# A change to a kernel

A Trainium2 kernel in Tile. Each change is traced through the code before it is run; then its result is given, and at the end why.

## The inputs

From the reference program:

~~~python
D_MODEL = 1024
BATCH = 1
SEQ = 256
DEPTH = 2
GRID_W = 64
CTX_LEN = 256
MIX = 256
N_BRANCH = 4
RET_HEADS = 4
RET_HEAD_DIM = MIX // RET_HEADS
CHUNK = 128
POOL_WINDOWS = (2, 4, 8, 16)
POOL_GROUP = MIX // len(POOL_WINDOWS)
FFT_GROUPS = 4
FFT_GROUP_DIM = MIX // FFT_GROUPS
D_FF = -(-8 * D_MODEL // (3 * 256)) * 256
IN_WIDTH = 9 * MIX + N_BRANCH * D_MODEL
ROPE_BASE = 10000.0
EPS = 1e-6
kernel_name = 'hybrid_retention_conv_fourier_pool_dit_block'
_drawn_inputs = setup_inputs
def setup_inputs(seed: int = 0) -> dict:
    key = jax.random.key(seed)
    ks = jax.random.split(key, 16)
    nrm = lambda k, shape, s: jax.random.normal(k, shape, jnp.float32) * s
    base_decay = jnp.asarray(np.log(2.0 ** (5 + np.arange(RET_HEADS)) - 1.0).astype(np.float32))
    return {
        'x': nrm(ks[0], (BATCH, SEQ, D_MODEL), 1.0),
        'c': nrm(ks[1], (BATCH, D_MODEL), 1.0),
        'ctx': nrm(ks[2], (BATCH, CTX_LEN, D_MODEL), 1.0),
        'c_ctx': nrm(ks[3], (D_MODEL,), 1.0),
        'w_mod': nrm(ks[4], (DEPTH, D_MODEL, 6 * D_MODEL), 0.5 * D_MODEL ** -0.5),
        'b_mod': nrm(ks[5], (DEPTH, 6 * D_MODEL), 0.02),
        'norm_g': 1.0 + nrm(ks[6], (DEPTH, 4, D_MODEL), 0.02),
        'w_in': nrm(ks[7], (DEPTH, D_MODEL, IN_WIDTH), D_MODEL ** -0.5),
        'ret_decay': base_decay[None, None, :] + nrm(ks[8], (DEPTH, 2, RET_HEADS), 0.1),
        'conv_w': nrm(ks[9], (DEPTH, 3, MIX), 3 ** -0.5),
        'pool_w': nrm(ks[10], (DEPTH, len(POOL_WINDOWS), POOL_GROUP, POOL_GROUP), POOL_GROUP ** -0.5),
        'pool_scale': 1.0 + nrm(ks[11], (DEPTH, MIX), 0.02),
        'w_branch': nrm(ks[12], (DEPTH, N_BRANCH, MIX, D_MODEL), MIX ** -0.5),
        'w_o': nrm(ks[13], (DEPTH, D_MODEL, D_MODEL), D_MODEL ** -0.5),
        'ffn_w_up': nrm(ks[14], (DEPTH, D_MODEL, 2 * D_FF), D_MODEL ** -0.5),
        'ffn_w_down': nrm(ks[15], (DEPTH, D_FF, D_MODEL), D_FF ** -0.5),
    }
def setup_inputs(seed=0):
    import zlib
    import numpy as np
    out = dict(_drawn_inputs(seed))
    spreads = {}
    factors = {}
    for name, (base, spread) in spreads.items():
        noise = np.random.default_rng([zlib.crc32(name.encode()), seed]).standard_normal(out[name].shape)
        drawn = base * np.exp(spread * noise) if base else spread * noise
        out[name] = __import__('jax').numpy.asarray(drawn.astype(out[name].dtype))
    for name, factor in factors.items():
        out[name] = (out[name] * factor).astype(out[name].dtype)
    return out
~~~

## The kernel

This version passes the check below. Parts that the changes do not touch are left out, as marked.

~~~python
from contextlib import ExitStack
from functools import partial
import concourse.bass as bass
import concourse.tile as tile
from concourse import mybir
from concourse._compat import with_exitstack
F32 = mybir.dt.float32
F32R = mybir.dt.float32r
BF16 = mybir.dt.bfloat16
AF = mybir.ActivationFunctionType
ALU = mybir.AluOpType
AX = mybir.AxisListType
PSUM = bass.MemoryType.PSUM
DRAM = bass.MemoryType.DRAM
P = 128
D = 1024
KC = D // P
SEQ = 256
MIX = 256
HEADS = 4
DH = 64
NBR = 4
DFF = 2816
NF = DFF // P
DEPTH = 2
EPS = 1e-6
LOG2E = 1.4426950408889634
VROW = 528
PIECE = 33
MOD_ORDER = (0, 2, 1, 3, 6, 8, 7, 9, 4, 5, 10, 11)
Q, K, V, G, BG, CG, XV, FU, PU, GATE = 0, 2, 4, 6, 8, 10, 12, 14, 16, 18
KEEP = 4
class Block:
    def __init__(self, src, name, n=1024, split=True):
        self.src, self.name, self.n, self.split = src, name, n, split
        self.raw = self.hi = self.lo = None
        self.done = False
class Step:
    def __init__(self, blocks, fn, free=None, tick=True):
        self.blocks, self.fn, self.tick = blocks, fn, tick
        self.free = blocks if free is None else free
class Weights:
    RAW, RING, AHEAD = 3, 4, 2
    def __init__(self, nc, raw, ring, blocks):
        self.nc, self.rawp, self.ring = nc, raw, ring
        self.blocks = blocks
        self.rung = [b for b in blocks if b.split]
        n = 0
        for i, b in enumerate(blocks):
            b.at, b.nth = i, n
            n += b.split
        self.loaded = self.cut = 0
        self.ahead, self.upto = self.AHEAD, 0
    def _load(self):
        b = self.blocks[self.loaded]
        old = self.blocks[self.loaded - self.RAW] if self.loaded >= self.RAW else None
        if old is not None and not (old.hi is not None if old.split else old.done):
            return False
        b.raw = self.rawp.tile([P, 1280], F32, tag="raw", name=f"raw_{b.name}")[:, : b.n]
        self.nc.sync.dma_start(b.raw, b.src)
        self.loaded += 1
        return True
    def _split(self):
        b = self.blocks[self.cut]
        if b.split:
            if b.nth >= self.RING and not self.rung[b.nth - self.RING].done:
                return False
            b.hi = self.ring.tile([P, 1280], F32R, tag="hi", name=f"hi_{b.name}")[:, : b.n]
            b.lo = self.ring.tile([P, 1280], F32R, tag="lo", name=f"lo_{b.name}")[:, : b.n]
            self.nc.scalar.activation(b.hi, b.raw, AF.Copy)
            self.nc.vector.tensor_tensor(b.lo, b.raw, b.hi.bitcast(F32), op=ALU.subtract)
        self.cut += 1
        return True
    def _due(self, upto):
        b = self.blocks[self.cut]
        return not b.split or b.nth <= self.blocks[upto].nth + self.ahead
    def pump(self, blocks):
        upto = self.upto = max([self.upto] + [b.at for b in blocks])
        more = True
        while more:
            more = False
            while self.loaded < len(self.blocks) and self._load():
                more = True
            while self.cut < self.loaded and self._due(upto) and self._split():
                more = True
        assert not blocks or self.cut > upto, (self.cut, upto)
@with_exitstack
def kernel_body(ctx: ExitStack, tc: tile.TileContext, a: dict, out: bass.AP):
    ctx.enter_context(tc.manual_schedule())
    nc = tc.nc
    def pool(name, bufs=1, stack=ctx, **kw):
        return stack.enter_context(tc.tile_pool(name=name, bufs=bufs, reuse_waits="tile", **kw))
    cst = pool("cst")
    dram = pool("scr", space=DRAM)
    sm = pool("sm", 4)
    md = pool("md")
    hp = pool("hp")
    rawp = pool("rawp", Weights.RAW)
    ring = pool("ring", Weights.RING)
    ps_a = pool("ps_a", 4, space=PSUM)
    ps_b = pool("ps_b", 3, space=PSUM)
    ps_m = pool("ps_m", 1, space=PSUM)
    banks = {"a": ps_a, "b": ps_b, "m": ps_m}
    def bank(tag, name, shape=None):
        t = banks[tag].tile([P, 512], F32, tag=tag, name=name)
        return t if shape is None else cut(t, shape)
    def cut(t, shape):
        n = 1
        for x in shape:
            n *= x
        t = t[:, :n]
        if len(shape) == 2:
            t = t.rearrange("p (a b) -> p a b", b=shape[1])
        if len(shape) == 3:
            t = t.rearrange("p (a b c) -> p a b c", b=shape[1], c=shape[2])
        return t
    def load(pl, shape, src, name, eng=None, **kw):
        t = pl.tile(shape, F32, name=name, **kw)
        (eng or nc.sync).dma_start(t, src)
        return t
    def split(hi, lo, src):
        nc.scalar.activation(hi, src, AF.Copy)
        nc.vector.tensor_tensor(lo, src, hi.bitcast(F32), op=ALU.subtract)
    def mm3(ps, st, mv, first, last):
        nc.tensor.matmul(ps, lhsT=st[0], rhs=mv[0], start=first, stop=False)
        nc.tensor.matmul(ps, lhsT=st[0], rhs=mv[1], start=False, stop=False)
        nc.tensor.matmul(ps, lhsT=st[1], rhs=mv[0], start=False, stop=last)
    sides = []
    def tick(n=2):
        for g in sides[:n]:
            sides.remove(g)
            if next(g, "end") != "end":
                sides.append(g)
# ... lines 134 to 137 left out
    mhalf = cst.tile([P, 4], F32, name="mhalf")
    nc.vector.memset(mhalf, -0.5)
    two = cst.tile([P, 2 * PIECE], F32, name="two")
    nc.vector.memset(two, 2.0)
    cs = cst.tile([P, KC, 32], F32, name="cs")
    nc.vector.memset(cs, 0.0)
    csig = cst.tile([P, 2, KC], F32, name="csig")
    nc.scalar.activation(csig, cin, AF.Sigmoid)
    nc.vector.tensor_tensor(cs[:, :, 0:2].rearrange("p k s -> p s k"), cin, csig, op=ALU.mult)
    bcol = load(cst, [P, DEPTH, 4, KC], a["b_col"], "bcol", nc.scalar)
    gcol = load(cst, [P, DEPTH, 2, KC], a["g_col"], "gcol", nc.scalar)
    chan = load(cst, [P, DEPTH, 2, 4], a["chan"], "chan", nc.scalar)
    bsel = load(cst, [P, 2], a["c_bsel"], "bsel", nc.scalar)
    rd = load(cst, [P, 18], a["ret"], "rd", nc.scalar)
    e12 = load(cst, [P, 2, 2 * PIECE], a["c_e12"], "e12", nc.scalar)
    kexp = load(cst, [P, 2, 2], a["c_kexp"], "kexp", nc.scalar)
    mods = {}
    gscr = dram.tile([DEPTH, P, 512], F32, name="gscr")
    def mod_mm(l, g, k, half, raw):
        if (l, g) not in mods:
            mods[l, g] = bank("m", f"modps{l}{g}")
        ps = mods[l, g]
        for j in range(2):
            q = 2 * half + j
            nc.tensor.matmul(
                ps[32 * q : 32 * q + 32, :],
                lhsT=cs[:, k, :],
                rhs=raw[:, j * 512 : (j + 1) * 512],
                start=(k == 0),
                stop=(k == KC - 1),
            )
    def mod_tiles(l, g):
        return [cst.tile([P, 2, KC], F32, name=f"{n}{l}{g}") for n in ("am", "sh")]
    def mod_cols(l, g, half, tiles, rows):
        pt = bank("b", f"modt{l}{g}{half}", [4, 64])
        hs = slice(64 * half, 64 * half + 64)
        for cb in range(4):
            nc.tensor.transpose(pt[:, cb, :], rows[hs, cb * P : (cb + 1) * P], ident[hs, hs])
        am, sh = tiles
        ks = slice(4 * half, 4 * half + 4)
        for s in range(2):
            b = [bcol[:, l, 2 * g + kind, ks] for kind in range(2)]
            nc.vector.tensor_tensor(sh[:, s, ks], pt[:, :, s], b[0], op=ALU.add)
            nc.vector.tensor_tensor(am[:, s, ks], pt[:, :, 32 + s], b[1], op=ALU.add)
            nc.vector.scalar_tensor_tensor(
                am[:, s, ks], am[:, s, ks], 1.0, gcol[:, l, g, ks], op0=ALU.add, op1=ALU.mult
            )
    def mod_end(l, g):
        if g < 2:
            rows = md.tile([P, 512], F32, tag="rows", name="modrows")
            nc.scalar.activation(rows, mods[l, g], AF.Copy)
            yield
            tiles = mod_tiles(l, g)
            for half in range(2):
                mod_cols(l, g, half, tiles, rows)
            mods[l, g] = tiles
        else:
            rows = load(md, [P, 512], a["b_row"][l], "brow", tag="rows")
            gain = load(md, [P, 512], a["g_row"][l], "gain", tag="gain")
            nc.vector.tensor_tensor(rows, mods[l, g], rows, op=ALU.add)
            nc.vector.tensor_tensor(rows, rows, gain, op=ALU.mult)
            nc.sync.dma_start(gscr[l], rows)
            yield
    def mod_steps(l, g):
        res = []
        for k in range(KC):
            bl = [Block(a["w_mod"][l, g, k, h], f"mod{l}{g}{k}{h}", split=False) for h in range(2)]
            def fn(k=k, bl=bl):
                for h in range(2):
                    mod_mm(l, g, k, h, bl[h].raw)
                if k == KC - 1:
                    sides.append(mod_end(l, g))
            res.append(Step(bl, fn, tick=False))
        return res
    def gate_row(pl, l, which, s):
        t = pl.tile([P, 2, 512], F32, tag="grow", name=f"grow{l}{which}{s}", bufs=2)
        row = gscr[l, 64 * which + s : 64 * which + s + 1, :]
        nc.sync.dma_start(t, bass.AP(row.tensor, row.offset, [[0, P], [32 * 512, 2], [1, 512]]))
        return t.rearrange("p a b -> p (a b)")
    vscr = [dram.tile([DEPTH * HEADS, VROW], F32, name=f"vscr{i}") for i in range(2)]
    kdec = cst.tile([P, DEPTH, 2, 2, HEADS], F32, name="kdec")
    def decays():
        n = 18
        t = lambda name: cst.tile([P, n], F32, name=name)
        neg, mag, e, den, s, s2, pol, lg = (t(x) for x in ("dneg", "dmag", "de", "dden", "ds", "ds2", "dpol", "dlg"))
        nc.vector.tensor_scalar(neg, rd, -1.0, None, op0=ALU.mult)
# ... lines 224 to 238 left out
        y = cst.tile([P, 2 * PIECE], F32, name="dy")
        nc.vector.tensor_scalar(y, e12[:, 0, :], lg[:, 0:1], None, op0=ALU.mult)
        nc.vector.scalar_tensor_tensor(y, e12[:, 1, :], lg[:, 1:2], y, op0=ALU.mult, op1=ALU.add)
        ky = cst.tile([P, DEPTH, 2, 2, HEADS], F32, name="dky")
        for l in range(DEPTH):
            for jt in range(2):
                for d in range(2):
# ... lines 246 to 249 left out
        v = cst.tile([P, 2 * PIECE], F32, name="dv")
# ... lines 251 to 260 left out
    def square(src, acc):
        junk = sm.tile([P, 512], BF16, tag="junk", name="junk", bufs=1)
        nc.scalar.activation(junk, src, AF.Square, scale=1.0 / 32.0, accum_out=acc)
    def rstd2(ss):
        ms = sm.tile([P, 1], F32, tag="ms", name="ms")
        nc.vector.tensor_scalar(ms, ss[:, 0:1], ss[:, 1:2], EPS, op0=ALU.add, op1=ALU.add)
        r = sm.tile([P, 1], F32, tag="rs", name="rs")
        nc.gpsimd.tensor_tensor(r, ms, mhalf[:, 0:1], op=ALU.pow)
        return r
    def pair(name):
        return sm.tile([P, 2], F32, tag="ss", name=name, bufs=6)
    halves = [slice(0, 512), slice(512, 1024)]
    def modulate(todo, s, am, sh, h):
        sl = slice(s * SEQ, (s + 1) * SEQ)
        fs = []
        for n, (k, src) in enumerate(todo):
            f = sm.tile([P, SEQ], F32, tag="hf", name="hf", bufs=4)
            sc, b = am[:, s, k : k + 1], sh[:, s, k : k + 1]
            if n % 4 == 1:
                nc.scalar.activation(f, src, AF.Identity, scale=sc, bias=b)
            else:
                nc.vector.tensor_scalar(f, src, sc, b, op0=ALU.mult, op1=ALU.add)
            fs.append(f)
        for (k, _), f in zip(todo, fs):
            split(h[0][k][:, sl], h[1][k][:, sl], f)
    def new_h(T, name):
        return [
            [hp.tile([P, T], F32R, tag=f"h{x}{k}", name=f"{name}{x}{k}") for k in range(KC)]
            for x in ("hi", "lo")
        ]
    xs = {}
    right = {}
    class Chain:
        def __init__(self, l, which, s, acc, ptag, hnext):
            self.l, self.which, self.s, self.acc, self.ptag, self.hnext = l, which, s, acc, ptag, hnext
            self.ts = (2 * s, 2 * s + 1)
            self.last = l == DEPTH - 1 and which == 1
            self.prod, self.rs, self.grow = {}, {}, None
        def load(self):
            self.grow = gate_row(right["g"], self.l, self.which, self.s)
        def one(self, t):
            acc = self.acc[t]
            self.prod[t] = right["g"].tile([P, 1024], F32, tag="big", name=f"prod{t}")
            ss = pair("ss")
            for n in range(2):
                square(acc[n], ss[:, n : n + 1])
                nc.vector.tensor_tensor(self.prod[t][:, halves[n]], acc[n], self.grow[:, halves[n]], op=ALU.mult)
            self.rs[t] = rstd2(ss)
# ... lines 309 to 321 left out
        def three(self, t):
            if not self.last:
                nc.vector.tensor_scalar(self.prod[t], xs[t], self.rs[t][:, 0:1], None, op0=ALU.mult)
        def turn(self, k0):
            l, which, s = self.l, self.which, self.s
            am, sh = mods[l, 1] if which == 0 else mods[l + 1, 0]
            todo = []
            for k in (k0, k0 + 1):
                pt = bank(self.ptag, f"xt{l}{which}{s}{k}")[:, :SEQ]
                for i, t in enumerate(self.ts):
                    nc.tensor.transpose(
                        pt[:, i * P : (i + 1) * P], self.prod[t][:, k * P : (k + 1) * P], ident
                    )
                todo.append((k, pt))
            modulate(todo, s, am, sh, self.hnext())
        def norms(self, ts):
            return [partial(f, t) for f in (self.one, self.two, self.three) for t in ts]
        def turns(self):
            return [partial(self.turn, k0) for k0 in range(0, KC, 2)]
    def staged(fns, wait=0):
        for _ in range(wait):
            yield
        for f in fns:
            f()
            yield
    ACC = {0: "aa", 1: "aa", 2: "bb", 3: "bm"}
    def doer(steps):
        def do(*fns):
            steps.append(Step([], lambda: [f() for f in fns], tick=False))
        return do
    def tail(steps, bl, fn, nt, chains, eager, before=None):
# ... lines 353 to 361 left out
        for ts in passes:
            for k in range(n, len(bl)):
                b = bl[k]
                for t in ts:
                    st = Step([b] if t == 0 else [], partial(fn, b, k, (t,)), tick=nt == 4)
                    st.free = [b] if t == nt - 1 else []
                    steps.append(st)
# ... lines 369 to 371 left out
            else:
                todo = c.norms(ts) + (c.turns() if ts[-1] % 2 else [])
                do(lambda todo=todo: sides.append(staged(todo)))
    def mixer(l, h, hnext, ctx_in=None):
        T = 512 if l == 0 else 256
        NS = T // SEQ
        NT = T // P
        ptag = ["b"]
        outer, early, late = ExitStack(), ExitStack(), ExitStack()
        P_ = {}
        steps = []
        def rt(tag, shape, name, bufs=1):
            n = 1
            for x in shape:
                n *= x
            return cut(P_["t"].tile([P, n], F32, tag=tag, name=name, bufs=bufs), shape)
        def ot(shape, name):
            return cut(P_["o"].tile([P, T + 32], F32, tag="o", name=name), shape)
        br, fix = [], {}
        vt = []
        do, at = doer(steps), partial
        def begin():
            bp = pool(f"br{l}", stack=outer)
            P_["m"] = pool(f"mg{l}", 2, stack=outer)
            P_["t"] = pool(f"rt{l}", stack=early)
            P_["o"] = pool(f"op{l}", 5 if l == 0 else 4, stack=early)
            for i in range(NBR):
                br.append([[bp.tile([P, T], F32R, name=f"br{l}{i}{c}{x}") for c in range(2)] for x in range(2)])
            t = P_["t"]
            vt.extend(rt(f"v{s}", [2, HEADS, DH], f"v{l}{s}") for s in range(2))
            fix["kt"] = rt("kt", [2, MIX], f"kt{l}")
            fix["pw"] = t.tile([P, 2, P], F32, name=f"pw{l}")
            nc.vector.memset(fix["pw"], 0.0)
        def fixed():
            t = P_["t"]
            fix["rope"] = load(t, [P, 2, SEQ], a["c_rope"], f"rope{l}")
            fix["inv"] = load(t, [P, 2, SEQ], a["c_inv"], f"inv{l}")
            fix["fcs"] = load(t, [P, 2 * P], a["c_fd"], f"fcs{l}")
            fix["fcn"] = load(t, [P, 2, 2, SEQ], a["c_fn"], f"fcn{l}")
            for c in range(2):
                for j in range(2):
                    b = slice(j * DH, (j + 1) * DH)
                    nc.sync.dma_start(fix["pw"][b, c, b], a["pool_w"][l, 2 * c + j])
        def proj(blk, name, ps=None, cols=slice(0, T)):
            if ps is None:
                ps = bank(ptag[0], name)[:, :T]
            for k in range(KC):
                sl = slice(k * P, (k + 1) * P)
                mm3(
                    ps[:, cols],
                    (blk.hi[:, sl], blk.lo[:, sl]),
                    (h[0][k][:, cols], h[1][k][:, cols]),
                    k == 0,
                    k == KC - 1,
                )
            return ps
        def center(ps, t):
            v3 = ps.rearrange("p (h d) -> p h d", d=DH)
            vm = sm.tile([P, HEADS], F32, tag="vm", name=f"vm{l}{t}")
            nc.vector.tensor_reduce(vm, v3, axis=AX.X, op=ALU.add)
            nc.vector.scalar_tensor_tensor(
                vt[t // 2][:, t % 2],
                vm.unsqueeze(2).to_broadcast([P, HEADS, DH]),
                -1.0 / DH,
                v3,
                op0=ALU.mult,
                op1=ALU.add,
            )
        def kv_ctx(blks):
            ps = [bank("b", f"kvps{t}") for t in range(2)]
            for k in range(KC):
                sl = slice((k % 2) * 512, (k % 2 + 1) * 512)
                w = blks[k // 2]
                for t in range(2):
                    ts = slice(SEQ + t * P, SEQ + (t + 1) * P)
                    mm3(ps[t], (h[0][k][:, ts], h[1][k][:, ts]), (w.hi[:, sl], w.lo[:, sl]), k == 0, k == KC - 1)
            for t in range(2):
                nc.scalar.activation(fix["kt"][:, t, :], ps[t][:, :MIX], AF.Copy)
                center(ps[t][:, MIX:], 2 + t)
            sides.append(both())
        def v_step(blks, s, tag=None):
            ps = bank(tag or ptag[0], f"vps{l}{s}", [2, MIX])
# ... lines 454 to 480 left out
        def g_step(blk, c):
            ps = proj(blk, f"gps{l}{c}")
            gs = rt("g", [T], f"g{l}{c}", 2)
            nc.scalar.activation(gs, ps, AF.Sigmoid)
            nc.vector.tensor_tensor(gs, gs, ps, op=ALU.mult)
            qk["g", c] = gs
            if c == 0 and l == 0:
                sides.append(both())
        def both():
            yield from retention(0)
            yield
            yield from retention(1)
        def vrow(i, hh, at, dims):
            row = vscr[i][l * HEADS + hh : l * HEADS + hh + 1, 0:1]
            return bass.AP(row.tensor, row.offset + at, dims)
        def retention(c):
# ... lines 497 to 561 left out
            def variance(s, ys):
                pv = bank("a", f"var{l}{c}{s}", [2, 2])
                for t in range(2):
                    nc.tensor.matmul(
                        pv[:, t, :], lhsT=ys[:, 0, t * P : (t + 1) * P], rhs=bsel, start=True, stop=True
                    )
                ms = sm.tile([P, 4], F32, tag="vms", name="vms")
                nc.vector.tensor_scalar(ms, pv.rearrange("p a b -> p (a b)"), EPS, None, op0=ALU.add)
                nc.gpsimd.tensor_tensor(ms, ms, mhalf, op=ALU.pow)
                rx = rt("rx", [4, DH], "rx", 2)
                nc.vector.tensor_copy(rx, ms.unsqueeze(2).to_broadcast([P, 4, DH]))
                return rx.rearrange("p a d -> p (a d)")
            def normed(s, ys, rx):
                pr = bank("a", f"yr{l}{c}{s}")[:, :SEQ]
                for t in range(2):
                    ts = slice(t * P, (t + 1) * P)
                    nc.tensor.matmul(pr[:, ts], lhsT=rx[:, ts], rhs=ident, start=True, stop=True)
                gy = ys[:, 1, :]
                nc.vector.tensor_tensor(gy, gy, pr, op=ALU.mult)
                sl = slice(s * SEQ, (s + 1) * SEQ)
                split(br[0][0][c][:, sl], br[0][1][c][:, sl], gy)
            yield
            am = {}
            for s in range(NS - 1, -1, -1):
                am[s] = scores(s)
                yield
# ... lines 588 to 593 left out
        def fourier(blk, c):
            ps = proj(blk, f"fu{l}{c}")
            u = ot([T], "fu")
            nc.scalar.activation(u, ps, AF.Copy)
            def rest():
                yield
                pf = []
                for s in range(NS):
                    pa = bank("a", f"fa{l}{c}{s}", [2, 2 * P])
                    for t in range(2):
                        lo = s * SEQ + t * P
                        nc.tensor.matmul(pa[:, t, :], lhsT=u[:, lo : lo + P], rhs=fix["fcs"], start=True, stop=True)
                    pf.append(ot([2, 2 * P], "pf") if NS == 2 else rt("pf", [2, 2 * P], "pf"))
                    nc.scalar.activation(pf[s], pa, AF.Copy)
                yield
                for s in range(NS):
                    pb = bank("a", f"fb{l}{c}{s}")[:, :SEQ]
                    for n in range(4):
                        t, j = n // 2, n % 2
                        nc.tensor.matmul(
                            pb,
                            lhsT=pf[s][:, t, j * P : (j + 1) * P],
                            rhs=fix["fcn"][:, t, j, :],
                            start=(n == 0),
                            stop=(n == 3),
                        )
                    sl = slice(s * SEQ, (s + 1) * SEQ)
                    split(br[2][0][c][:, sl], br[2][1][c][:, sl], pb)
            sides.append(rest())
        PW = SEQ + 16
        def pooling(blk, c):
            ps = proj(blk, f"pu{l}{c}")
            up = ot([NS, PW], "up")
            nc.vector.memset(up[:, :, 0:8], 0.0)
            nc.vector.memset(up[:, :, 8 + SEQ :], 0.0)
            nc.scalar.activation(up[:, :, 8 : 8 + SEQ], ps.rearrange("p (s n) -> p s n", n=SEQ), AF.Copy)
            s2 = ot([NS, PW], "s2")
            nc.vector.tensor_tensor(s2[:, :, 1:PW], up[:, :, 0 : PW - 1], up[:, :, 1:PW], op=ALU.add)
            z = ot([NS, SEQ], "z")
            at = lambda x, r, o: x[r, :, 8 + o : 8 + o + SEQ]
            lo_, hi_ = slice(0, DH), slice(DH, P)
            if c == 0:
                nc.vector.tensor_tensor(z[hi_], at(s2, hi_, -1), at(s2, hi_, 1), op=ALU.add)
                nc.vector.tensor_copy(z[lo_], at(s2, lo_, 0))
            else:
                s4 = ot([NS, PW], "s4")
                nc.vector.tensor_tensor(s4[:, :, 2 : PW - 1], s2[:, :, 1 : PW - 2], s2[:, :, 3:PW], op=ALU.add)
                nc.vector.tensor_tensor(z[lo_], at(s4, lo_, -2), at(s4, lo_, 2), op=ALU.add)
                nc.vector.tensor_tensor(
                    s2[hi_, :, 4 : PW - 3], s4[hi_, :, 2 : PW - 5], s4[hi_, :, 6 : PW - 1], op=ALU.add
                )
                nc.vector.tensor_tensor(z[hi_], at(s2, hi_, -4), at(s2, hi_, 4), op=ALU.add)
            nc.vector.tensor_tensor(
                z, z, fix["inv"][:, c : c + 1, :].to_broadcast([P, NS, SEQ]), op=ALU.mult
            )
            nc.vector.tensor_tensor(z, z, up[:, :, 8 : 8 + SEQ], op=ALU.subtract)
            def rest():
                yield
                pm = bank("a", f"pm{l}{c}")[:, :T]
                nc.tensor.matmul(
                    pm, lhsT=fix["pw"][:, c, :], rhs=z.rearrange("p s n -> p (s n)"), start=True, stop=True
                )
                f = rt("pmf", [T], "pmf")
                nc.scalar.activation(f, pm, AF.Copy, scale=chan[:, l, c, 3:4])
                split(br[3][0][c], br[3][1][c], f)
            sides.append(rest())
        r3 = lambda x: x.rearrange("p (s n) -> p s n", n=SEQ)
        cv = {}
        def conv_cg(blk, c):
            ps = proj(blk, f"cg{l}{c}")
            cv["c"] = ot([T], "cgs")
            nc.scalar.activation(cv["c"], ps, AF.Copy)
        def conv_xv(blk, c):
            ps = proj(blk, f"xv{l}{c}")
            u = ot([NS, SEQ + 2], "cu")
            nc.vector.memset(u[:, :, 0:1], 0.0)
            nc.vector.memset(u[:, :, SEQ + 1 :], 0.0)
            nc.vector.tensor_tensor(u[:, :, 1 : SEQ + 1], r3(ps), r3(cv["c"]), op=ALU.mult)
            w = ot([T], "cv")
            nc.scalar.activation(r3(w), u[:, :, 0:SEQ], AF.Copy, scale=chan[:, l, c, 0:1])
            for j in (1, 2):
# ... lines 675 to 678 left out
        def conv_bg(blk, c):
            ps = proj(blk, f"bg{l}{c}")
            w = cv["w"]
            nc.vector.tensor_tensor(w, w, ps, op=ALU.mult)
            split(br[1][0][c], br[1][1][c], w)
        def w_in(cb):
            return Block(a["w_in"][l, cb], f"in{l}{cb}")
        def add(fn, cb, *args):
            b = w_in(cb)
            steps.append(Step([b], lambda: fn(b, *args)))
        def add_many(fn, bl):
            steps.append(Step(bl, lambda: fn(bl)))
        def set_tag(t):
            ptag[0] = t
        def v_blocks():
            return [Block(a["w_v"][l, i], f"v{l}{i}") for i in range(2)]
        def qkg_steps(c):
            add(rotated, K + c, False, c)
            add(rotated, Q + c, True, c)
            add(g_step, G + c, c)
        def rest_steps():
            for c in range(2):
                add(fourier, FU + c, c)
                add(conv_cg, CG + c, c)
                add(conv_xv, XV + c, c)
                add(conv_bg, BG + c, c)
            for c in range(2):
                add(pooling, PU + c, c)
        steps.append(Step([], begin, tick=False))
        if l == 0:
            lat, ctx_ = slice(0, SEQ), slice(SEQ, T)
            vb, kb, qb = v_blocks(), w_in(K), w_in(Q)
            part = {}
            def first(b, n):
                part[n] = proj(b, f"{n}ps{l}0", ps=bank("b", f"{n}ps{l}0")[:, :T], cols=lat)
            do(lambda: ctx_in[0](partial(rt, "am", [512], bufs=3), partial(rt, "ys", [512], bufs=2)))
            steps.append(Step(vb, lambda: v_step(vb, 0), free=[]))
            do(ctx_in[1])
            steps.append(Step([kb], lambda: first(kb, "k"), free=[]))
            steps.append(Step([qb], lambda: first(qb, "q"), free=[]))
            do(ctx_in[2], fixed)
            steps.append(Step([], lambda: v_step(vb, 1, "a"), free=vb))
            steps.append(Step([], lambda: rotated(kb, False, 0, part["k"], ctx_), free=[kb]))
            steps.append(Step([], lambda: rotated(qb, True, 0, part["q"], ctx_), free=[qb]))
            add(g_step, G, 0)
            qkg_steps(1)
        else:
            do(lambda: set_tag("a"))
            add_many(lambda b: v_step(b, 0), v_blocks())
            do(fixed)
            qkg_steps(0)
            qkg_steps(1)
            do(drain_sides, lambda: set_tag("b"))
            add_many(kv_ctx, [Block(a["w_kv"][i], f"kv{i}") for i in range(4)])
        rest_steps()
        mg, merged = {}, {}
        acc = {}
        def gate(blk, m, i):
            ps = proj(blk, f"gate{l}{m}{i}")
            sg = P_["m"].tile([P, T], F32, tag="sg", name="sg", bufs=3)
            nc.scalar.activation(sg, ps, AF.Sigmoid)
            pb = bank("b", f"pb{l}{m}{i}")[:, :T]
            for c in range(2):
                sl = slice(1024 + c * P, 1024 + (c + 1) * P)
                mm3(pb, (blk.hi[:, sl], blk.lo[:, sl]), (br[i][0][c], br[i][1][c]), c == 0, c == 1)
            if m not in mg:
                mg[m] = P_["m"].tile([P, T], F32, tag="mg", name="mg")
                nc.vector.tensor_tensor(mg[m], sg, pb, op=ALU.mult)
            else:
                nc.vector.tensor_tensor(sg, sg, pb, op=ALU.mult)
                nc.vector.tensor_tensor(mg[m], mg[m], sg, op=ALU.add)
        def close_early():
            early.close()
            P_["l"] = pool(f"lt{l}", stack=late)
            if l == 0:
                xp = pool("xp", side="right")
                right["g"] = pool("gp", 2, side="right")
                for t in range(4):
                    src = a["x"] if t < 2 else a["ctx"]
                    xs[t] = load(xp, [P, D], src[(t % 2) * P : (t % 2 + 1) * P, :], f"xr{t}")
        def merge(m):
            parts = [P_["l"].tile([P, T], F32R, name=f"m{x}{l}{m}") for x in ("h", "l")]
            split(*parts, mg.pop(m))
            merged[m] = parts
        def wo(blk, m, ts):
            for t in ts:
                if t not in acc:
                    acc[t] = [bank(ACC[t][n], f"wo{l}{t}{n}") for n in range(2)]
                st = [x[:, t * P : (t + 1) * P] for x in merged[m]]
                for n in range(2):
                    mm3(acc[t][n], st, (blk.hi[:, halves[n]], blk.lo[:, halves[n]]), m == 0, m == KC - 1)
        chains = [Chain(l, 0, s, acc, "ab"[s] if NS == 2 else "b", hnext) for s in range(NS)]
        order = [(0, 1), (0, 2), (1, 1), (1, 2), (0, 3), (1, 3), (0, 0), (1, 0)]
        order += [(m, i) for m in range(2, KC) for i in (1, 2, 3, 0)]
        seen = {}
        for m, i in order:
            b = Block(a["w_gate"][l, m, i], f"gt{l}{m}{i}", 1280)
            steps.append(Step([b], lambda b=b, m=m, i=i: gate(b, m, i)))
            seen[m] = seen.get(m, 0) + 1
            if seen[m] == NBR:
# ... lines 779 to 784 left out
        def close():
            late.close()
            outer.close()
        return steps, close, chains
    def ffn(l, h, hnext, before, chains):
        T = 512 if l == 0 else 256
        NS = T // SEQ
        outer, early, late = ExitStack(), ExitStack(), ExitStack()
        P_ = {}
        sh_, sl_, sc_ = [], [], []
        steps = []
        do, at = doer(steps), partial
        def begin():
            P_["s"] = pool(f"s{l}", stack=outer)
            P_["t"] = pool(f"ft{l}", 2, stack=early)
        pps = {}
        def up_mm(blk, b, cols, tag):
            if b not in pps:
                pps[b] = bank(tag, f"up{l}{b}")[:, :T]
            for k in range(KC):
                sl = slice(k * P, (k + 1) * P)
                mm3(
                    pps[b][:, cols],
                    (blk.hi[:, sl], blk.lo[:, sl]),
                    (h[0][k][:, cols], h[1][k][:, cols]),
                    k == 0,
                    k == KC - 1,
                )
        sgs = {}
        def up_a(f):
            sg = P_["t"].tile([P, T], F32, tag="sg", name="fsg")
            nc.scalar.activation(sg, pps[f], AF.Sigmoid)
            nc.vector.tensor_tensor(sg, sg, pps[f], op=ALU.mult)
            sgs[f] = sg
        def up_u(f):
            sg, u = sgs.pop(f), pps[NF + f]
            sf = P_["t"].tile([P, SEQ], F32, tag="sf", name="sf")
            nc.vector.tensor_tensor(sf, sg[:, :SEQ], u[:, :SEQ], op=ALU.mult)
            if NS == 2:
                sc = P_["s"].tile([P, SEQ], F32, name=f"sc{f}")
                nc.vector.tensor_tensor(sc, sg[:, SEQ:], u[:, SEQ:], op=ALU.mult)
                sc_.append(sc)
            hi = P_["s"].tile([P, SEQ], F32R, name=f"shi{f}")
            lo = P_["s"].tile([P, SEQ], F32R, name=f"slo{f}")
# ... lines 829 to 831 left out
        def up_block(b):
            return Block(a["w_up"][l, b], f"up{l}{b}")
# ... lines 834 to 845 left out
                def fn(f=f, b=b, blk=blk):
                    up_mm(blk, b, ctx_, None)
                    (up_a if b == f else up_u)(f)
# ... lines 849 to 856 left out
                def fn(f=f, b=b, blk=blk):
                    up_mm(blk, b, slice(0, T), "b")
                    (up_a if b == f else up_u)(f)
                steps.append(Step([blk], fn))
        acc, csplit = {}, {}
        def ctx_split(k):
            hi = P_["c"].tile([P, SEQ], F32R, tag="chi", name="chi")
            lo = P_["c"].tile([P, SEQ], F32R, tag="clo", name="clo")
            split(hi, lo, sc_[k])
            csplit[k] = (hi, lo)
        def down(blk, k, ts):
            for t in ts:
                if t not in acc:
                    acc[t] = [bank(ACC[t][n], f"dn{l}{t}{n}") for n in range(2)]
                if t == 2 and k not in csplit:
                    ctx_split(k)
                part = (sh_[k], sl_[k]) if t < 2 else csplit[k]
                st = [x[:, (t % 2) * P : (t % 2 + 1) * P] for x in part]
                for n in range(2):
                    mm3(acc[t][n], st, (blk.hi[:, halves[n]], blk.lo[:, halves[n]]), k == 0, k == NF - 1)
        def mid():
            early.close()
            P_["c"] = pool(f"fc{l}", KEEP, stack=late)
        ends = [Chain(l, 1, s, acc, "ab"[s], hnext) for s in range(NS)]
        do(*[c.load for c in ends])
        if NS == 2:
            do(mid)
        bl = [Block(a["w_down"][l, k], f"dn{l}{k}") for k in range(NF)]
        tail(steps, bl, down, T // P, ends, [] if l == 0 else [(0,), (1,)], ctx_split if NS == 2 else None)
        def close():
            late.close()
            early.close()
            outer.close()
        return steps, close
    def drain_sides():
        while sides:
            tick()
    def weave(steps, extra, first, last):
        res, extra, n, put = [], list(extra), 0, 0
        total = len(extra)
        for st in steps:
            res.append(st)
            if st.blocks and st.tick:
                n += 1
                while extra and put < total * (n - first) / (last - first):
                    res.append(extra.pop(0))
                    put += 1
        assert not extra
        return res
    h = {}
    def get_h(key, T):
        def fn():
            if key not in h:
                h[key] = new_h(T, f"h{key}")
            return h[key]
        return fn
    first = [
        [Block(a["w_mod"][0, 0, k, half], f"mod00{k}{half}", split=False) for k in range(KC)] for half in range(2)
    ]
    h0 = get_h(0, 512)()
    xn, xt = {}, {}
    def x_load(t, tiles):
        src = a["x"] if t < 2 else a["ctx"]
        xn[t] = tiles
        for n in range(2):
            nc.sync.dma_start(tiles[n], src[(t % 2) * P : (t % 2 + 1) * P, halves[n]])
    def x_norm(ts):
        r = {}
        for t in ts:
            ss = pair("ss0")
            for n in range(2):
                square(xn[t][n], ss[:, n : n + 1])
            r[t] = rstd2(ss)
        for t in ts:
            for n in range(2):
                nc.vector.tensor_scalar(xn[t][n], xn[t][n], r[t][:, 0:1], None, op0=ALU.mult)
    def x_turn(s, k):
        pt = bank("a", f"x0t{s}{k}")[:, :SEQ]
        for i, t in enumerate((2 * s, 2 * s + 1)):
            src = xn[t][k // 4][:, (k % 4) * P : (k % 4 + 1) * P]
            nc.tensor.transpose(pt[:, i * P : (i + 1) * P], src, ident)
        return pt
    def lat_turn():
        for k in range(KC):
            xt[k] = x0.tile([P, SEQ], F32, name=f"x0s{k}")
            nc.vector.tensor_copy(xt[k], x_turn(0, k))
    steps = []
    tiles = mod_tiles(0, 0)
    def mod_first(half, k):
        mod_mm(0, 0, k, half, first[half][k].raw)
        if k == KC - 1:
            hs = slice(64 * half, 64 * half + 64)
            rows = md.tile([P, 512], F32, tag=("rows", "gain")[half], name="modrows")
            nc.scalar.activation(rows[hs], mods[0, 0][hs], AF.Copy)
            mod_cols(0, 0, half, tiles, rows)
    def lat_hidden(half):
        modulate([(k, xt[k]) for k in range(4 * half, 4 * half + 4)], 0, *tiles, h0)
    def ctx_load(*rt):
        for t in (2, 3):
            x_load(t, [rt[t - 2](name=f"x{t}{n}") for n in range(2)])
    def ctx_norm():
        x_norm((2, 3))
        next(decay)
        sides.append(decay)
    def ctx_hidden():
        for k in range(0, KC, 2):
            modulate([(k, x_turn(1, k)), (k + 1, x_turn(1, k + 1))], 1, *tiles, h0)
    decay = decays()
    plan = {
        (0, 0): [lambda: x_norm((0, 1))],
        (0, 2): [lambda: next(decay)],
        (0, 3): [lat_turn, lambda: next(decay)],
        (1, 0): [lambda: lat_hidden(0)],
    }
    for t in range(2):
        both = x0.tile([P, D], F32, name=f"x{t}")
        x_load(t, [both[:, half] for half in halves])
    for half in range(2):
        for k in range(KC):
            def fn(half=half, k=k):
                mod_first(half, k)
                for f in plan.get((half, k), []):
                    f()
            steps.append(Step([first[half][k]], fn, tick=False))
    def cut_to(n):
        weights.ahead = n
        weights.pump([])
    def started():
        cut_to(0)
        lat_hidden(1)
        cut_to(Weights.AHEAD)
        start.close()
    steps.append(Step([], started, tick=False))
    mix0, end0, ch0 = mixer(0, h0, get_h("m0", 512), (ctx_load, ctx_norm, ctx_hidden))
    steps += weave(mix0, mod_steps(0, 1) + mod_steps(0, 2) + mod_steps(1, 0), 6, 46)
    ff0_h = get_h("m0", 512)
    parts = {}
    class Later:
        def __init__(self, key):
            self.key = key
        def __getitem__(self, i):
            return h[self.key][i]
    ff0, end1 = ffn(0, Later("m0"), get_h("f0", 512), end0, ch0)
    steps += weave(ff0, mod_steps(1, 1) + mod_steps(1, 2), 5, 42)
    mix1, end2, ch1 = mixer(1, Later("f0"), get_h("m1", 256))
    mix1.insert(0, Step([], end1, tick=False))
    steps += mix1
    ff1, end3 = ffn(1, Later("m1"), None, end2, ch1)
    steps += ff1
    blocks, had = [], set()
    for st in steps:
        for b in st.blocks:
            if id(b) not in had:
                had.add(id(b))
                blocks.append(b)
    weights = Weights(nc, rawp, ring, blocks)
    weights.ahead = -1
    for st in steps:
        weights.pump(st.blocks)
        st.fn()
        for b in st.free:
            b.done = True
        if st.tick:
            tick()
    drain_sides()
    end3()
def _layouts(v):
    import numpy as np
    c = np.ascontiguousarray
    d = {"x": c(v["x"][0]), "ctx": c(v["ctx"][0])}
    d["c_in"] = c(np.stack([v["c"][0].reshape(KC, P).T, v["c_ctx"].reshape(KC, P).T], 1))
    wm = v["w_mod"].reshape(DEPTH, KC, P, 12, 512)[:, :, :, list(MOD_ORDER)]
    wm = wm.reshape(DEPTH, KC, P, 3, 2, 2, 512).transpose(0, 3, 1, 4, 2, 5, 6)
    d["w_mod"] = c(wm).reshape(DEPTH, 3, KC, 2, P, 1024)
    b = v["b_mod"].reshape(DEPTH, 6, KC, P)[:, [0, 1, 3, 4]]
    d["b_col"] = c(b.transpose(3, 0, 1, 2))
    d["g_col"] = c(v["norm_g"][:, [0, 2]].reshape(DEPTH, 2, KC, P).transpose(3, 0, 1, 2))
    rows = v["b_mod"].reshape(DEPTH, 12, 512)[:, [4, 5, 10, 11]]
    d["b_row"] = c(np.repeat(rows, 32, axis=1))
    rows = v["norm_g"][:, [1, 3]].reshape(DEPTH, 4, 512)
    d["g_row"] = c(np.repeat(rows, 32, axis=1))
    wi = v["w_in"].reshape(DEPTH, KC, P, 50, P).transpose(0, 3, 2, 1, 4)
    d["w_in"] = c(wi).reshape(DEPTH, 50, P, 1024)
    wv = v["w_in"][:, :, 512:768].reshape(DEPTH, 2, 4, P, MIX).transpose(0, 1, 3, 2, 4)
    d["w_v"] = c(wv).reshape(DEPTH, 2, P, 1024)
    wk = v["w_in"][1][:, 256:768].reshape(4, 2, P, 512).transpose(0, 2, 1, 3)
    d["w_kv"] = c(wk).reshape(4, P, 1024)
    wg = d["w_in"][:, GATE:].reshape(DEPTH, NBR, KC, P, 1024).transpose(0, 2, 1, 3, 4)
    wb = v["w_branch"].reshape(DEPTH, NBR, 2, P, KC, P).transpose(0, 4, 1, 3, 2, 5)
    d["w_gate"] = np.concatenate([wg, wb.reshape(DEPTH, KC, NBR, P, 2 * P)], 4)
    d["w_in"] = c(d["w_in"][:, :GATE])
    d["w_o"] = c(v["w_o"]).reshape(DEPTH, KC, P, D)
    wu = v["ffn_w_up"].reshape(DEPTH, KC, P, 2 * NF, P).transpose(0, 3, 2, 1, 4)
    d["w_up"] = c(wu).reshape(DEPTH, 2 * NF, P, 1024)
    d["w_down"] = c(v["ffn_w_down"]).reshape(DEPTH, NF, P, D)
    chan = np.concatenate([v["conv_w"], v["pool_scale"][:, None]], 1)
    d["chan"] = c(chan.reshape(DEPTH, 4, 2, P).transpose(3, 0, 2, 1))
    d["pool_w"] = c(v["pool_w"])
    r = v["ret_decay"]
    byrow = np.repeat(r.transpose(0, 2, 1).reshape(DEPTH * HEADS, 2), 16, axis=0)
    d["ret"] = c(np.concatenate([byrow, np.repeat(r.reshape(1, 16), P, axis=0)], 1))
    return d
def _constants():
# ... lines 1060 to 1064 left out
    e = (p[:, None] % 16) * PIECE + np.arange(PIECE) - 256
    e = np.concatenate([e, -e], 1)
    d["c_e12"] = np.stack([np.maximum(e, 0), np.maximum(-e, 0)], 1).astype(f4)
    j = p[:, None] + P * np.arange(2)
# ... lines 1069 to 1086 left out
    inv = np.zeros((P, 2, SEQ))
# ... lines 1088 to 1092 left out
def kernel(**inputs):
# ... lines 1094 to 1099 left out
    for name, x in feed.items():
        arrays[f"in_{name}"] = x
        args[name] = nc.dram_tensor(f"in_{name}", x.shape, mybir.dt.from_np(x.dtype), kind="ExternalInput").ap()
    out = nc.dram_tensor("out_0", (SEQ, D), F32, kind="ExternalOutput").ap()
# ... lines 1104 to 1108 left out
~~~

## The check

Each version is built for the chip and then run in the instruction-level simulator with its race detector on. The run must end, and the outputs must be finite and agree with the reference within bounds. A version can fail by a data race, a semaphore race, a deadlock, NaN or inf, wrong values, a read of memory that it has not written, or a refusal by the build. The simulator fills memory that was never written with NaN and refuses most reads of bytes that still belong to an earlier tile. Tile gives a tile its slot at its first write; tiles of one tag take their slots in the order in which the code first writes them, while other ready work may be reordered; a deadlock over slots is found when the kernel is built.

## Change 1, to the kernel above

~~~diff
--- before.py
+++ after.py
@@ -31,8 +31,9 @@
 Q, K, V, G, BG, CG, XV, FU, PU, GATE = 0, 2, 4, 6, 8, 10, 12, 14, 16, 18
 KEEP = 4
 class Block:
-    def __init__(self, src, name, n=1024, split=True):
+    def __init__(self, src, name, n=1024, split=True, tag=None):
         self.src, self.name, self.n, self.split = src, name, n, split
+        self.tag = tag or ("raw" if split else "mraw")
         self.raw = self.hi = self.lo = None
         self.done = False
 class Step:
@@ -40,7 +41,7 @@
         self.blocks, self.fn, self.tick = blocks, fn, tick
         self.free = blocks if free is None else free
 class Weights:
-    RAW, RING, AHEAD = 3, 4, 2
+    RAW, RING, AHEAD = 2, 4, 2
     def __init__(self, nc, raw, ring, blocks):
         self.nc, self.rawp, self.ring = nc, raw, ring
         self.blocks = blocks
@@ -50,13 +51,17 @@
             b.at, b.nth = i, n
             n += b.split
         self.loaded = self.cut = 0
+        self.prior = {"raw": [], "mraw": []}
         self.ahead, self.upto = self.AHEAD, 0
     def _load(self):
         b = self.blocks[self.loaded]
-        old = self.blocks[self.loaded - self.RAW] if self.loaded >= self.RAW else None
+        prior = self.prior[b.tag]
+        old = prior[-self.RAW] if len(prior) >= self.RAW else None
         if old is not None and not (old.hi is not None if old.split else old.done):
             return False
-        b.raw = self.rawp.tile([P, 1280], F32, tag="raw", name=f"raw_{b.name}")[:, : b.n]
+        n = 1280 if b.tag == "raw" else 1024
+        b.raw = self.rawp.tile([P, n], F32, tag=b.tag, name=f"raw_{b.name}")[:, : b.n]
+        prior.append(b)
         self.nc.sync.dma_start(b.raw, b.src)
         self.loaded += 1
         return True
@@ -182,7 +187,7 @@
             nc.vector.scalar_tensor_tensor(
                 am[:, s, ks], am[:, s, ks], 1.0, gcol[:, l, g, ks], op0=ALU.add, op1=ALU.mult
             )
-    def mod_end(l, g):
+    def mod_end(l, g, const):
         if g < 2:
             rows = md.tile([P, 512], F32, tag="rows", name="modrows")
             nc.scalar.activation(rows, mods[l, g], AF.Copy)
@@ -192,10 +197,9 @@
                 mod_cols(l, g, half, tiles, rows)
             mods[l, g] = tiles
         else:
-            rows = load(md, [P, 512], a["b_row"][l], "brow", tag="rows")
-            gain = load(md, [P, 512], a["g_row"][l], "gain", tag="gain")
-            nc.vector.tensor_tensor(rows, mods[l, g], rows, op=ALU.add)
-            nc.vector.tensor_tensor(rows, rows, gain, op=ALU.mult)
+            rows = md.tile([P, 512], F32, tag="rows", name="grows")
+            nc.vector.tensor_tensor(rows, mods[l, g], const.raw[:, :512], op=ALU.add)
+            nc.vector.tensor_tensor(rows, rows, const.raw[:, 512:], op=ALU.mult)
             nc.sync.dma_start(gscr[l], rows)
             yield
     def mod_steps(l, g):
@@ -205,9 +209,12 @@
             def fn(k=k, bl=bl):
                 for h in range(2):
                     mod_mm(l, g, k, h, bl[h].raw)
-                if k == KC - 1:
-                    sides.append(mod_end(l, g))
+                if k == KC - 1 and g < 2:
+                    sides.append(mod_end(l, g, None))
             res.append(Step(bl, fn, tick=False))
+        if g == 2:
+            const = Block(a["mod_row"][l], f"modrow{l}", split=False)
+            res.append(Step([const], lambda: list(mod_end(l, g, const)), tick=False))
         return res
     def gate_row(pl, l, which, s):
         t = pl.tile([P, 2, 512], F32, tag="grow", name=f"grow{l}{which}{s}", bufs=2)
@@ -274,7 +281,7 @@
         sl = slice(s * SEQ, (s + 1) * SEQ)
         fs = []
         for n, (k, src) in enumerate(todo):
-            f = sm.tile([P, SEQ], F32, tag="hf", name="hf", bufs=4)
+            f = sm.tile([P, SEQ], F32, tag="hf", name="hf", bufs=3)
             sc, b = am[:, s, k : k + 1], sh[:, s, k : k + 1]
             if n % 4 == 1:
                 nc.scalar.activation(f, src, AF.Identity, scale=sc, bias=b)
@@ -405,7 +412,6 @@
         def fixed():
             t = P_["t"]
             fix["rope"] = load(t, [P, 2, SEQ], a["c_rope"], f"rope{l}")
-            fix["inv"] = load(t, [P, 2, SEQ], a["c_inv"], f"inv{l}")
             fix["fcs"] = load(t, [P, 2 * P], a["c_fd"], f"fcs{l}")
             fix["fcn"] = load(t, [P, 2, 2, SEQ], a["c_fn"], f"fcn{l}")
             for c in range(2):
@@ -622,6 +628,7 @@
             sides.append(rest())
         PW = SEQ + 16
         def pooling(blk, c):
+            inv = load(P_["t"], [P, 1, SEQ], a["c_inv"][:, c : c + 1], f"inv{l}{c}", tag="inv")
             ps = proj(blk, f"pu{l}{c}")
             up = ot([NS, PW], "up")
             nc.vector.memset(up[:, :, 0:8], 0.0)
@@ -643,9 +650,7 @@
                     s2[hi_, :, 4 : PW - 3], s4[hi_, :, 2 : PW - 5], s4[hi_, :, 6 : PW - 1], op=ALU.add
                 )
                 nc.vector.tensor_tensor(z[hi_], at(s2, hi_, -4), at(s2, hi_, 4), op=ALU.add)
-            nc.vector.tensor_tensor(
-                z, z, fix["inv"][:, c : c + 1, :].to_broadcast([P, NS, SEQ]), op=ALU.mult
-            )
+            nc.vector.tensor_tensor(z, z, inv.to_broadcast([P, NS, SEQ]), op=ALU.mult)
             nc.vector.tensor_tensor(z, z, up[:, :, 8 : 8 + SEQ], op=ALU.subtract)
             def rest():
                 yield
@@ -653,7 +658,7 @@
                 nc.tensor.matmul(
                     pm, lhsT=fix["pw"][:, c, :], rhs=z.rearrange("p s n -> p (s n)"), start=True, stop=True
                 )
-                f = rt("pmf", [T], "pmf")
+                f = ot([T], "pmf")
                 nc.scalar.activation(f, pm, AF.Copy, scale=chan[:, l, c, 3:4])
                 split(br[3][0][c], br[3][1][c], f)
             sides.append(rest())
@@ -735,7 +740,7 @@
         acc = {}
         def gate(blk, m, i):
             ps = proj(blk, f"gate{l}{m}{i}")
-            sg = P_["m"].tile([P, T], F32, tag="sg", name="sg", bufs=3)
+            sg = P_["m"].tile([P, T], F32, tag="sg", name="sg", bufs=2)
             nc.scalar.activation(sg, ps, AF.Sigmoid)
             pb = bank("b", f"pb{l}{m}{i}")[:, :T]
             for c in range(2):
@@ -911,7 +916,7 @@
             return h[key]
         return fn
     first = [
-        [Block(a["w_mod"][0, 0, k, half], f"mod00{k}{half}", split=False) for k in range(KC)] for half in range(2)
+        [Block(a["w_mod"][0, 0, k, half], f"mod00{k}{half}", split=False, tag=("raw", "mraw")[k % 2]) for k in range(KC)] for half in range(2)
     ]
     h0 = get_h(0, 512)()
     xn, xt = {}, {}
@@ -946,7 +951,7 @@
         mod_mm(0, 0, k, half, first[half][k].raw)
         if k == KC - 1:
             hs = slice(64 * half, 64 * half + 64)
-            rows = md.tile([P, 512], F32, tag=("rows", "gain")[half], name="modrows")
+            rows = md.tile([P, 512], F32, tag="rows", name="modrows")
             nc.scalar.activation(rows[hs], mods[0, 0][hs], AF.Copy)
             mod_cols(0, 0, half, tiles, rows)
     def lat_hidden(half):
@@ -1031,10 +1036,8 @@
     b = v["b_mod"].reshape(DEPTH, 6, KC, P)[:, [0, 1, 3, 4]]
     d["b_col"] = c(b.transpose(3, 0, 1, 2))
     d["g_col"] = c(v["norm_g"][:, [0, 2]].reshape(DEPTH, 2, KC, P).transpose(3, 0, 1, 2))
-    rows = v["b_mod"].reshape(DEPTH, 12, 512)[:, [4, 5, 10, 11]]
-    d["b_row"] = c(np.repeat(rows, 32, axis=1))
-    rows = v["norm_g"][:, [1, 3]].reshape(DEPTH, 4, 512)
-    d["g_row"] = c(np.repeat(rows, 32, axis=1))
+    rows = [v["b_mod"].reshape(DEPTH, 12, 512)[:, [4, 5, 10, 11]], v["norm_g"][:, [1, 3]].reshape(DEPTH, 4, 512)]
+    d["mod_row"] = np.repeat(np.concatenate(rows, 2), 32, axis=1)
     wi = v["w_in"].reshape(DEPTH, KC, P, 50, P).transpose(0, 3, 2, 1, 4)
     d["w_in"] = c(wi).reshape(DEPTH, 50, P, 1024)
     wv = v["w_in"][:, :, 512:768].reshape(DEPTH, 2, 4, P, MIX).transpose(0, 1, 3, 2, 4)
~~~

### Trace

1. Hunks in order.
- `Block` gains `tag`: "raw" for split blocks, "mraw" otherwise.
- `RAW` goes from 3 to 2, which sets `bufs` of `rawp`.
- `prior` holds one list per tag; `_load` gates on `prior[-self.RAW]`, with "raw" tiles [128,1280] and "mraw" tiles [128,1024].
- `mod_end` for g == 2 takes bias and gain from `const.raw`, writes a "rows" tile in `md`, and becomes its own Step.
- `modulate`: tag "hf" in `sm`, [128,256] fp32, `bufs` 4 to 3.
- `inv` is loaded per `pooling` call, tag "inv", one slot, [128,1,256].
- `pmf` moves from pool `rt` to tag "o".
- `gate`: tag "sg" `bufs` 3 to 2.
- `first` blocks alternate "raw" and "mraw" by k % 2.
- `mod_first` uses tag "rows" for both halves.
- `_layouts` replaces `b_row` and `g_row` by `mod_row`.

2. Loader, first trips. Blocks 0..15 are `first`, all unsplit. `pump` for step 0 loads blocks 0 (raw), 1 (mraw), 2 (raw), 3 (mraw). Block 4 finds `prior["raw"][-2]` = block 0 with `done` False and stops. `_due` is true for unsplit blocks, so `cut` = 4 > `upto` = 0. After step 0, `b.done = True` lets block 4 load, behind the `mod_mm` that reads block 0. Can a slot be requested before its holder's readers are traced? An unsplit holder needs `done`, a split holder needs `old.hi is not None`, which `_split` sets where it traces both reads of `raw`. Each reuse follows its readers. Last trip of `first`: blocks 12 and 14 hold the "raw" slots, and the first `v_blocks` block loads once block 12 is done.

3. Loader, woven part. A `mod_steps` step needs two "mraw" blocks at once, and two slots exist. The second block looks at the second block of the previous mod step, which is done before this step's `pump`. The `const` block looks at block h = 0 of step k = 7, an earlier step. `add_many(kv_ctx, ...)` takes four split blocks, within `RING` = 4. The assert `self.cut > upto` is met in these cases.

4. `mod_end`, g == 2. `mod_row` concatenates two (2,4,512) arrays on axis 2 to (2,4,1024), repeated 32 times on axis 1 to (2,128,1024). `a["mod_row"][l]` is [128,1024], matching `n` = 1024. Columns `:512` are the bias and `512:` the gain, as the two `tensor_tensor` lines use them. The first has one PSUM input and one SBUF input; the second has two SBUF inputs, both from partition 0. `list(...)` runs the generator before `done` is set. The single "m" bank of `mods[l, 2]` is read in this step, which precedes step k = 0 of group (1,0) in the `extra` list. The feeding loop in `kernel` is partly left out. The operands are legal and written first.

5. `mod_first`, one "rows" slot. Half 0 writes `rows[0:64]` and `mod_cols` transposes `rows[hs, ...]` straight after. The half 1 tile is first written eight steps later, on partitions 64..127, and only those are read. The release of the first tile hangs on four transposes that need nothing from half 1. No cycle forms here.

6. `modulate`, tag "hf". The function has two loops. The first allocates `f` and writes it for every entry of `todo`; the second, `for (k, _), f in zip(todo, fs): split(...)`, holds the only reads of each `f`. So `len(todo)` tiles are live together in program order. `Chain.turn` passes two entries and `ctx_hidden` two. `lat_hidden` passes `range(4 * half, 4 * half + 4)`, four entries, which equals the old `bufs=4`. With `bufs=3` the first call, `plan[(1, 0)]`, traces:
- n = 0, VectorE `tensor_scalar`, slot 0
- n = 1, ScalarE `activation`, slot 1
- n = 2, VectorE, slot 2
- n = 3, VectorE (3 % 4 is not 1), no slot free.

Which instruction frees a slot? `f0` is released after `split`: a ScalarE copy into `hi` and the VectorE `tensor_tensor(lo, src, hi...)`. That subtract is traced after the write of `f3`, on the same engine. The subtracts for `f1` and `f2` come later still, so no slot can be released by an instruction traced ahead of the write of `f3`.

7. Does reordering break the cycle? Ready work may be moved past a write that lacks a slot, and with that freedom the subtract of `f0` would run first and the cycle would open. This kernel, however, begins with `ctx.enter_context(tc.manual_schedule())`. The Trainium skill does not say what that call does. The printed code treats trace order as binding: `_load` and `_split` return False until the old holder's readers are traced, `tick`, `sides` and `weave` place work by hand, "hf" had exactly the four slots of the longest `todo`, and `RING` equals the four blocks of `kv_ctx`. If the VectorE instructions keep trace order, the Trainium skill's page "PSUM — Partial Sum Buffer" states that the VectorE queue is strict FIFO. The write of `f3` then blocks on the release of `f0`, and the subtract that releases `f0` stands behind it in that queue. The cycle has two instructions and does not depend on timing.

8. `inv`. `pooling(c=0)` loads the slot and reads it in `tensor_tensor(z, z, inv.to_broadcast(...))` within the same call; the c = 1 load comes after that read. The source `c_inv[:, c : c + 1]` is [128,1,256], the tile's shape. One slot is enough.

9. `pmf` on tag "o" (5 slots in layer 0, 4 in layer 1). Order of tiles: `up0, s2_0, z0`, the `tick` passes the `yield`, then `up1, s2_1, z1, s4`, and only then `rest` of c = 0 with `pmf0`. In layer 1, `up1` takes the fourth slot, `s2_1` and `z1` reuse `up0` and `s2_0`. `s4` then needs a slot while `z0` is unread; this sequence is unchanged by the diff. `pmf0` comes after the matmul on `z0`, when `up1`, `s2_1` and `s4` have had all their reads traced. If slots rotate strictly, `s4` follows `z0` four tiles later, and the passing code resolves this only if other tick positions or a free-slot pick apply; `rotated` and `tail` are partly left out. `pmf0` adds no tile ahead of an unread holder on the printed lines.

10. `sg` with two slots. Each `sg` is written, then read by the products in the same `gate` call, before the next is allocated. One is live at a time in trace order. Space: `rawp` grows from 15360 to 2·5120 + 2·4096 = 18432 bytes, against savings in "gain" (2048), "hf" (1024), "inv" (1024), "pmf" and "sg" (2048 each at T = 512).

11. Weighing. The loader, `mod_row`, "rows", "inv" and "sg" close on printed lines. The fault met first is in `lat_hidden(0)`: four "hf" tiles written before any is read, three slots, and the releasing subtract behind the blocked write on VectorE. It is certain under trace order, and only a scheduler free to reorder inside `manual_schedule` would avoid it. The forecast is a deadlock over slots, reported when the kernel is built.

Verdict before the run: it deadlocks (chance of passing: 22 in 100).

### Result

The version deadlocked.

~~~text
DeadlockException: Deadlock detected!
Tile hf_310 (needed by I-311, InstTensorScalarPtr from kernel.py::289) is waiting for a slot of tag 'hf' (without tag= or offset=, a tile's tag is its name) of pool 'sm' (bufs=3); all of that tag's slots are held by hf_304, hf_306, hf_308.
Tile raw_in02_363 (needed by I-364, InstDMACopy from kernel.py::65) is waiting for a slot of tag 'raw' of pool 'rawp' (bufs=2); all of that tag's slots are held by raw_v00_336, raw_v01_342.
If the tiles on a line above must be live at the same time, raise bufs= for their tag or give some of them another tag.
  line 1107, in kernel: with tile.TileContext(nc) as tc:
~~~

## Trying a fix

Step 6 found this: `hf_310` is the fourth write of `lat_hidden(0)`, behind `hf_304`, `hf_306` and `hf_308` in three slots. `raw_in02_363` waits behind it, since the split of `raw_v00_336` is traced later. The repair must bound live tiles; pairs keep `bufs=3` and its saving.

~~~diff
--- before.py
+++ after.py
@@ -956,5 +956,6 @@
             mod_cols(0, 0, half, tiles, rows)
     def lat_hidden(half):
-        modulate([(k, xt[k]) for k in range(4 * half, 4 * half + 4)], 0, *tiles, h0)
+        for k in range(4 * half, 4 * half + 4, 2):
+            modulate([(k, xt[k]), (k + 1, xt[k + 1])], 0, *tiles, h0)
     def ctx_load(*rt):
         for t in (2, 3):
~~~

Every printed `modulate` call now passes two entries. A third or fourth "hf" write follows the splits of the first pair, so its slot can be released, and the weight split behind it can run. No tile grows. One more entry per half goes through ScalarE, a rounding difference at most. Still open are the SBUF total and the extra `const` step, which shifts the woven steps against `sides` and the single "m" bank. Passing is likely. Chance of passing: 77 in 100.

The patched version deadlocked.

~~~text
DeadlockException: Deadlock detected!
Tile raw_mod0210_1682 (needed by I-1683, InstDMACopy from kernel.py::65) is waiting for a slot of tag 'mraw' of pool 'rawp' (bufs=2); all of that tag's slots are held by raw_mod0200_1607, raw_mod0201_1609.
Tile modps02_1677 (needed by I-1678, InstMatmult from kernel.py::167) is waiting for a slot of tag 'm' of pool 'ps_m' (bufs=1); all of that tag's slots are held by modps01_949.
If the tiles on a line above must be live at the same time, raise bufs= for their tag or give some of them another tag.
  line 1108, in kernel: with tile.TileContext(nc) as tc:
~~~

### A second try, on top of the first

The "hf" fault is gone; another one that it hid now shows. `modps02_1677` waits for the bank of `modps01_949`, and `raw_mod0210_1682` for two tiles that the blocked matmuls read. The `const` step raises `total` in the first `weave` from 24 to 25. The last step of group (0, 1) has `put` = 7, the first of (0, 2) has `put` = 8. At 24/40 they follow counted steps 18 and 20, at 25/40 steps 18 and 19, so one `tick` instead of two lies between. It advances two generators, and likely others stand first. The `rows` copy that frees the bank is then traced too late, likely behind ScalarE work that needs the stalled TensorE. The repair must trace that copy before the next group; its own step does so whatever `weave` and `sides` hold.

~~~diff
--- before.py
+++ after.py
@@ -211,5 +211,7 @@
                     mod_mm(l, g, k, h, bl[h].raw)
                 if k == KC - 1 and g < 2:
-                    sides.append(mod_end(l, g, None))
+                    end = mod_end(l, g, None)
+                    next(end)
+                    sides.append(end)
             res.append(Step(bl, fn, tick=False))
         if g == 2:
~~~

`next(end)` traces the bank's only reader right after its last matmul, for groups (0, 1), (1, 0) and (1, 1); the `const` steps already read theirs inline. The "rows" slot then stays held until `mod_cols` runs, with about eight woven steps before the next writer. `mod_cols` comes one advance earlier and still takes "b" banks. No tile grows. The remaining risk is a third hidden fault in the later layers or left-out lines; a pass is more likely than not. Chance of passing: 77 in 100.

The patched version passed the check.

The passing run confirms that both deadlocks are gone, though the patched version was not run on a chip. The patch cures both: pairs fit three "hf" slots, and the bank's reader is traced before the next group. It gives up the four-entry batch and some of the freedom in placing the `rows` copy. `next(end)` also acts for (1, 0) and (1, 1), where no run shows a need. That other generators stood first in `sides`, and that the copy stood behind ScalarE work that needs the stalled TensorE, stay guesses resting on left-out lines.

## Why change 1 failed

For "hf" the rule is the one the message states: tiles that must be live together each need a slot of their tag. The count comes from the two loops of `modulate` and the longest `todo`; before the change `bufs=4` equalled it.

The second fault follows the same rule on tag "m", which has one bank: the reader of a group's `mods` tile must not be traced behind work that waits for the next group's matmuls. In the passing kernel no line enforced this. `mod_end` was appended to `sides`, and the spacing that `weave` gave with 24 entries left enough calls of `tick` before group (0, 2) began. The separate `const` step changed that spacing. Its own bank read was traced at once by `list(...)`, but the read for (0, 1) still waited for a turn in `sides`. The run with only the "hf" repair shows that the bank fault needed a mend of its own. Raising `bufs` of "hf" alone would leave the "m" order as it was.

On a chip. The build stops while the instructions are being ordered, so no program exists and nothing reaches a chip.

The trace in hindsight. The forecast of a deadlock was right, and step 6 decided it. Step 7 rested on an inference about `manual_schedule`; the result settles that the blocked write was not bypassed. Step 9 is false in one part: it orders the "o" tiles by their `ot` calls and lets `z1` take a slot before `s4`. A slot is given at the first write, and for c = 1 `s4` is written before `z1`, so `z1` is the tile that comes four after `z0`. Its "only if" is false too: the read that frees `z0` is a TensorE matmul, and a VectorE write can wait for it although it is traced later, as long as that matmul does not itself stand behind the waiting write. Step 9 also rested on left-out lines and left the slot choice open; no message lists an "o" tile, and the patched version passes with `pmf` on "o".

Step 4 checked the "m" bank only from group (0, 2) to (1, 0). The trace did not count what the added `const` step does to `weave`, so it missed the fault between (0, 1) and (0, 2) that the first try's run showed. Its caution over the partly left-out `kernel` proved harmless, since the patched version passes with that feed unchanged. Steps 2 and 3 did not foresee the "raw" line of the first message, which did not return once "hf" was mended. Step 3 is also false for the mod step right after a `const` block: its second block looks at that `const` block, which is done by then, so nothing fails there.

To carry over. When a change lowers `bufs` of a tag in a kernel under `manual_schedule`, find every caller of the function that allocates it and count the tiles written before the first of them is read; where the largest count exceeds `bufs`, a write waits for a read that is traced later. It deadlocks if that read stands behind the waiting write, in the same queue or through other waits; a later read that the stall does not hold up is safe. When it adds a step to a woven list, recount where the other steps land and whether the last read of each single-slot tile can still run while the first write of the next tile of its tag waits.
